# A change to a kernel

A Trainium2 kernel in raw Bass. Each change is traced through the code before it is run; then its result is given, and at the end why.

## The inputs

From the reference program:

~~~python
D_MODEL = 1024
BATCH = 1
SEQ = 1024
DEPTH = 2
DEC_BATCH = 8
DEC_SEQ = 16
PAST_LEN = 512
CHUNK = 64
QBLOCK = 128
EPS = 1e-6
NEG = -1e30
CONV_W = 256
CONV_K = 3
MLA_HEADS = 4
Q_LORA = 256
KV_LORA = 128
QK_NOPE = 128
QK_ROPE = 64
V_HEAD = 128
MLA_W = MLA_HEADS * V_HEAD
MLA_THETA = 10000.0
MLA_SCALE = (QK_NOPE + QK_ROPE) ** -0.5
SWA_HEADS = 4
SWA_KV_HEADS = 2
SWA_G = SWA_HEADS // SWA_KV_HEADS
SWA_HD = 64
SWA_W = SWA_HEADS * SWA_HD
WINDOW = 128
SWA_CACHE = WINDOW - CHUNK
SWA_THETA = 150000.0
D_MIX = CONV_W + MLA_W + SWA_W
IN_SIZES = (CONV_W, CONV_W, CONV_W, CONV_W,
            Q_LORA, KV_LORA, QK_ROPE, MLA_W,
            SWA_HEADS * SWA_HD, SWA_KV_HEADS * SWA_HD, SWA_KV_HEADS * SWA_HD, SWA_W)
D_IN = sum(IN_SIZES)
kernel_name = "hybrid_stream_conv_mla_swasink_step"
_drawn_inputs = setup_inputs
def setup_inputs(seed: int = 0) -> dict:
    key = jax.random.key(seed)
    ks = jax.random.split(key, 21)
    def nrm(k, shape, scale):
        return jax.random.normal(k, shape, jnp.float32) * scale
    return {
        "x_prompt": nrm(ks[0], (BATCH, SEQ, D_MODEL), 1.0),
        "x_sample": nrm(ks[1], (DEC_BATCH, DEC_SEQ, D_MODEL), 1.0),
        "c_prompt": nrm(ks[2], (BATCH, D_MODEL), 1.0),
        "c_sample": nrm(ks[3], (DEC_BATCH, D_MODEL), 1.0),
        "cache_conv": nrm(ks[4], (DEPTH, DEC_BATCH, CONV_K - 1, CONV_W), 1.0),
        "cache_mla_ckv": nrm(ks[5], (DEPTH, DEC_BATCH, PAST_LEN, KV_LORA), 1.0),
        "cache_mla_krope": nrm(ks[6], (DEPTH, DEC_BATCH, PAST_LEN, QK_ROPE), 1.0),
        "cache_swa_k": nrm(ks[7], (DEPTH, DEC_BATCH, SWA_CACHE, SWA_KV_HEADS, SWA_HD), 1.0),
        "cache_swa_v": nrm(ks[8], (DEPTH, DEC_BATCH, SWA_CACHE, SWA_KV_HEADS, SWA_HD), 1.0),
        "norm_g": 1.0 + nrm(ks[9], (DEPTH, D_MODEL), 0.05),
        "w_mod": nrm(ks[10], (DEPTH, D_MODEL, 3 * D_MODEL), D_MODEL ** -0.5),
        "b_mod": nrm(ks[11], (DEPTH, 3 * D_MODEL), 0.01),
        "w_in": nrm(ks[12], (DEPTH, D_MODEL, D_IN), D_MODEL ** -0.5),
        "conv_w": nrm(ks[13], (DEPTH, CONV_K, CONV_W), CONV_K ** -0.5),
        "q_norm_g": 1.0 + nrm(ks[14], (DEPTH, Q_LORA), 0.05),
        "kv_norm_g": 1.0 + nrm(ks[15], (DEPTH, KV_LORA), 0.05),
        "w_uq": nrm(ks[16], (DEPTH, Q_LORA, MLA_HEADS * (QK_NOPE + QK_ROPE)), Q_LORA ** -0.5),
        "w_ukv": nrm(ks[17], (DEPTH, KV_LORA, MLA_HEADS * (QK_NOPE + V_HEAD)), KV_LORA ** -0.5),
        "swa_sink": nrm(ks[18], (DEPTH, SWA_HEADS), 1.0),
        "w_out": nrm(ks[19], (DEPTH, D_MIX, D_MODEL), D_MIX ** -0.5),
        "final_norm_g": 1.0 + nrm(ks[20], (D_MODEL,), 0.05),
    }
def setup_inputs(seed=0):
    import zlib
    import numpy as np
    out = dict(_drawn_inputs(seed))
    spreads = {}
    factors = {'cache_mla_krope': 3.418, 'q_norm_g': 8.0, 'swa_sink': 8.0}
    for name, (base, spread) in spreads.items():
        noise = np.random.default_rng([zlib.crc32(name.encode()), seed]).standard_normal(out[name].shape)
        drawn = base * np.exp(spread * noise) if base else spread * noise
        out[name] = __import__('jax').numpy.asarray(drawn.astype(out[name].dtype))
    for name, factor in factors.items():
        out[name] = (out[name] * factor).astype(out[name].dtype)
    return out
~~~

## The kernel

This version passes the check below. Parts that the changes do not touch are left out, as marked.

~~~python
import numpy as np
import concourse.bass as bass
from concourse import mybir
F32 = mybir.dt.float32
F32R = mybir.dt.float32r
BF16 = mybir.dt.bfloat16
ACT = mybir.ActivationFunctionType
ALU = mybir.AluOpType
AX = mybir.AxisListType
P = 128
D = 1024
KD = D // P
DEPTH = 2
SEQ, NB, TS = 1024, 8, 16
NTOK = SEQ + NB * TS
TILES = NTOK // P
ST = TILES - 1
PAST = 512
BLK = 384
# ... lines 20 to 24 left out
MLA_SCALE = (128 + 64) ** -0.5
# ... lines 26 to 28 left out
KV_KR, Q_LAT, M_G0, M_G1, S_Q, SK_SV, S_G, CV_H, CV_C, CV_B, CV_G = range(11)
PAIRS = [(1280, 192), (1024, 256), (1472, 256), (1728, 256), (1984, 256), (2240, 256), (2496, 256),
         (0, 256), (512, 256), (256, 256), (768, 256)]
NIN, NOUT = 2 * len(PAIRS), KD
WHOLE = 2
NWHOLE = 2 * WHOLE
SEVENS = len(PAIRS) - WHOLE
T3, B11, B21, T2, T1, T4, B22, B12 = range(8)
UNITS = 8
RING_SLOTS = 4
S3, S1, S2, S4 = range(4)
ORDER_B = (6, 7, 2, 3, 4, 5, 0, 1)
NSUM = NIN + 2 * NOUT
NDONE = NWHOLE + 2 * NOUT
# ... lines 43 to 49 stand in the diff
    loads = [("in", i) for i in range(2, len(PAIRS))] + [("uq", 0), ("ukv", 0)]
# ... lines 51 to 66 left out
V_G, V_BMOD, V_QG, V_KVG, V_CONV, V_ROWS = 0, 8, 32, 34, 35, 41
# ... lines 68 to 144 left out
SCALAR_STEPS = steps(SCALAR_ORDER, range(0, HEADS * NBLK, 2), [n for n in range(NUNITS) if COPIER[n] == 0])
# ... lines 146 to 152 stand in the diff
    def at(self, layer, k):
        return layer * self.per + k + self.first
class Lane:
    def __init__(self, eng, layer, own=None):
        self.eng, self.layer, self.own, self.count = eng, layer, own, {}
    def link(self, ins, sig=None):
        sig = sig or self.own
        ins.then_inc(sig.sem, 1)
        begun = sig.per - sig.first if self.layer == -1 else 0
        self.count[sig.name] = self.count.get(sig.name, begun) + 1
        self.eng.wait_ge(sig.sem, sig.at(self.layer, self.count[sig.name]))
def build(nc, io):
    H_AT, X_AT, G_AT, RAW_AT, SPL_AT, TAB_AT, ZT_AT, N_AT, SM_AT = (
        0, 73728, 115200, 152064, 168448, 184832, 194048, 203424, 221856)
    base = -(-nc.sbuf_base // 32) * 32
    def at(name, off, shape, dt=F32):
        return nc.alloc_sbuf_tensor_at(name, shape, dt, offset=base + off)
# ... lines 170 to 177 left out
    krT = at("krT", X_AT + 18432, [P, NTOK])
    sqT = at("sqT", X_AT + 23040, [P, 2, NTOK])
    skT = at("skT", X_AT + 32256, [P, NTOK])
    sv = at("sv", X_AT + 36864, [P, TILES, P])
    ckv_c = [at(f"ckv_c{i}", a, [P, 2, 4, P]) for i, a in enumerate((X_AT, X_AT + 32256))]
    mix = at("mix", G_AT, [P, KD, NTOK])
# ... lines 184 to 198 left out
    mg = at("mg", X_AT + 23040, [P, 4, NTOK])
# ... lines 200 to 215 left out
    tab = at("tab", TAB_AT, [P, 2, NTOK])
    qas = at("qas", ZT_AT + 2048, [P, NB, 64])
    rot = at("rot", ZT_AT, [P, NTOK])
# ... lines 219 to 250 left out
    vec = sm("vec", [P, V_ROWS])
# ... lines 252 to 256 left out
    p16 = at("p16", mixed_at, [P, BLK])
    p167 = at("p167", mixed_at + 4 * BLK, [P, BLK])
# ... lines 259 to 264 left out
    state = sm("state", [P, 2, 2 + 2 * NB])
# ... lines 266 to 286 left out
    psum = nc.alloc_psum_tensor("psum", [P, 8, 512], F32)
# ... lines 288 to 291 left out
    mg_kept = nc.dram_tensor("gate_scratch", (P, 4, NTOK), F32).ap()
    def sg(name, per=0, first=0):
        return Signal(nc, name, per, first)
# ... lines 295 to 297 left out
    tab_in = sg("rope_table_landed", 16 * 3, 16)
# ... lines 299 to 332 left out
    u_used = sg("weight_unit_used", UNITS * SEVENS)
    p1_mm = sg("first_product_summed", SEVENS)
# ... lines 335 to 347 stand in the diff
    qsq_T = sg("query_squares_turned", 3)
# ... lines 349 to 432 left out
    def b3(t):
        return t.rearrange("p (n t) -> p n t", t=BLK)
# ... lines 435 to 441 left out
    QUADS = [(0, 32), (32, 0), (64, 96), (96, 64)]
    def w_slot(c):
        return c % 2 if c < NIN else (0, 1, 2, 3, 4, 5, 0, 1, 2, 3)[c - NIN]
    def w_views(c, last, load=None):
# ... lines 446 to 450 left out
        pair = c // 2
# ... lines 452 to 455 left out
        if pair in (S_Q, S_G):
# ... lines 457 to 460 left out
    def unit_view(p, u, last):
# ... lines 462 to 464 left out
        if p in (S_Q, S_G):
            return s, count, raw[:, s, ks, :].rearrange("p k (a g d) -> p k g a d", a=2, g=2)[:, :, j]
        return s, count, raw[:, s, ks, j * P:(j + 1) * P]
    def as_unit(p, w):
# ... lines 469 to 474 stand in the diff
        g = GROUP_OF[j]
# ... lines 476 to 508 left out
    with nc.Block() as block:
        @block.sync
        def _(sp):
# ... lines 512 to 532 left out
            def layer(L, last):
# ... lines 534 to 575 left out
                        sp.dma_start(raw[:, slot, 0:6, :], src).then_inc(sem, 16)
# ... lines 577 to 582 stand in the diff
                        sp.wait_ge(qa_mm.sem, qa_mm.at(lane.layer, HEADS * NBLK))
# ... lines 584 to 589 left out
                    sp.dma_start(ckv_c[s][:], io["cache_mla_ckv"][L, b]).then_inc(mlc_in[b].sem, 16)
# ... lines 591 to 604 stand in the diff
                            sp.dma_start(sv_half[i][64:128, 0:w, :], sv[0:64, 4 * i + 1:4 * i + 1 + w, :])\
                                .then_inc(svh_in.sem, 16)
                sp.wait_ge(pv_p.sem, pv_p.at(lane.layer, 5))
                for i in range(2):
                    sp.dma_start(sv_s[i][0:CH], io["cache_swa_v"][L, i]).then_inc(sws_in.sem, 16)
                    for j in range(4):
                        b = 4 * i + j
                        sp.dma_start(sv_s[i][CH:OWN_KEYS, j, :], sv[TS * b:TS * b + TS, ST, :]).then_inc(sws_in.sem, 16)
# ... lines 613 to 618 left out
                sp.dma_start(io["mla_kropeT"][L], krT[0:64, :]).then_inc(outs.sem, 16)
                sp.dma_start(io["swa_kT"][L], skT[:, SEQ - CH:NTOK]).then_inc(outs.sem, 16)
                sp.dma_start(io["swa_v"][L], sv[:, ST - 1:TILES, :]).then_inc(outs.sem, 16)
                sp.wait_ge(z_dve.sem, z_dve.at(lane.layer, 2 * CV_B + 1))
                sp.dma_start(io["conv_stateT"][L], state[:]).then_inc(outs.sem, 16)
# ... lines 624 to 630 stand in the diff
                place = {step: n for n, step in enumerate(TENSOR_STEPS)}
# ... lines 632 to 655 left out
                for k in range(KD):
                    sp.wait_ge(z_dve.sem, z_dve.at(lane.layer, NIN + k + 1))
# ... lines 658 to 660 left out
                for j, k in enumerate(ORDER_B):
                    sp.wait_ge(z_dve.sem, z_dve.at(lane.layer, NIN + NOUT + j + 1))
# ... lines 663 to 681 left out
        def _(pool):
# ... lines 683 to 750 left out
            def first_root(n):
                pool.wait_ge(s_mean.sem, n + 1)
                ts = slice(3 * n, 3 * n + 3)
# ... lines 754 to 761 left out
        def _(pe):
# ... lines 763 to 843 left out
            def layer(L, last):
# ... lines 845 to 968 left out
                def area_products(w, toks, bank, start, stop):
                    w_h, w_l = unit_hi[w % RING_SLOTS], unit_lo[w % RING_SLOTS]
                    t_h, t_l = toks
                    for k in range(4):
                        for i, (w_, h) in enumerate(((w_h, t_h), (w_l, t_h), (w_h, t_l))):
                            mm = pe.matmul(psum[:, bank, 0:BLK], w_[:, k, :], h[:, k, :],
                                           start=(start and k == 0 and i == 0), stop=(stop and k == 3 and i == 2))
                    return mm
                def seven(p, then):
# ... lines 978 to 980 left out
                    def summed(i):
                        if n == 0:
                            pe.wait_ge(tok_lo.sem, tok_lo.at(lane.layer, i + 1))
                        lo_part = toksum_lo[i][:]
                        if i < 2:
                            return toksum_hi[i][:], lo_part
                        return (h_hi if i == S2 else h_lo)[:, 0:4, blk(1)], lo_part
                    def plain(half, b):
                        ks = slice(4 * half, 4 * half + 4)
                        return h_hi[:, ks, blk(b)], h_lo[:, ks, blk(b)]
                    pe.wait_ge(z_dve.sem, z_dve.at(lane.layer, 2 * p - 1))
                    unit(T3)
                    area_products(T3, summed(S3), 1, True, True).then_inc(u_used.sem, 1)
                    then("T3")
                    unit(B11)
                    area_products(B11, plain(0, 0), 0, True, True).then_inc(p1_mm.sem, 1)
                    then("P1")
                    area_products(B11, plain(0, 2), 2, True, False).then_inc(u_used.sem, 1)
# ... lines 999 to 1002 left out
                    pe.wait_ge(p1_c.sem, p1_c.at(lane.layer, n + 1))
                    area_products(B21, plain(1, 0), 0, True, True).then_inc(u_used.sem, 1)
                    then("B21")
                    pe.wait_ge(z_dve.sem, z_dve.at(lane.layer, 2 * p))
                    unit(T2)
                    area_products(T2, summed(S2), 4, True, True).then_inc(u_used.sem, 1)
                    then("T2")
                    unit(T1)
                    area_products(T1, summed(S1), 3, True, True).then_inc(u_used.sem, 1)
                    then("T1")
                    unit(T4)
                    pe.wait_ge(shared.sem, shared.at(lane.layer, 2 * n + 1))
# ... lines 1015 to 1025 stand in the diff
                if L == 0:
                    layer_0_in()
# ... lines 1028 to 1064 left out
                def turn_values(n):
                    if n:
                        pe.wait_ge(svt_c.sem, svt_c.at(lane.layer, n))
                    else:
                        pe.wait_ge(z_dve.sem, z_dve.at(lane.layer, 2 * SK_SV + 2))
                        pe.wait_ge(q_ok.sem, q_ok.at(lane.layer, 1))
                    for i in range(4 if n < 2 else 1):
                        mm = pe.transpose(psum[:, 7, tile(i)], svT[:, tile(4 * n + i)], ident[:])
                    mm.then_inc(svt_T.sem, 1)
                def with_latents(after):
                    if after == "B11":
                        raw_turn(0)
                    elif after == "B21":
                        raw_turn(1)
                    elif after == "T2":
                        squares_turn(2)
                        raw_turn(2)
# ... lines 1082 to 1088 stand in the diff
                        turn_latents(2)
                        sample_query_spread()
                for p in range(WHOLE, SK_SV):
                    seven(p, lambda after: None)
                seven(SK_SV, with_latents)
                def local_scores(t):
                    if t:
                        pe.wait_ge(expd_p.sem, expd_p.at(lane.layer, t))
                    else:
                        pe.wait_ge(roped.sem, roped.at(lane.layer, 4))
# ... lines 1099 to 1122 left out
                def local_turn(t):
                    pe.wait_ge(probs_ok_p.sem, probs_ok_p.at(lane.layer, t + 1))
                    if t:
                        pe.wait_ge(gated_p.sem, gated_p.at(lane.layer, t))
                    for h in range(HEADS):
                        w = P if t < ST else OWN_KEYS
                        mm = pe.transpose(local_t[0:w, h // 2, P * (h % 2):P * (h % 2) + P], probs_p[t % 2][:, h, 0:w],
                                          ident[:])
                    mm.then_inc(turned_p.sem, 1)
                def local_weigh(t):
# ... lines 1133 to 1158 left out
                def query_weights(k):
# ... lines 1160 to 1164 left out
                        mm = pe.matmul(psum[:, 6 + k, tile(h)], w_uqT[:, h, tile(k)], w_ukT[:, h, :], start=True, stop=True)
# ... lines 1166 to 1180 stand in the diff
                            if t < ST:
# ... lines 1182 to 1188 stand in the diff
                for p in range(S_G, len(PAIRS)):
                    seven(p, with_local(2 * (p - S_G)))
                query_weights(0)
                query_weights(1)
                def ring_free(step):
                    what, m = RING[RING.index(step) - 4]
                    if what == "rope":
                        pe.wait_ge(roped.sem, roped.at(lane.layer, 4 + m + 1))
# ... lines 1197 to 1199 left out
                def q_rope(m):
                    n, j = divmod(m, 2)
                    if m == 0:
                        pe.wait_ge(up_lo.sem, up_lo.at(lane.layer, 1))
                        pe.wait_ge(z_dve.sem, z_dve.at(lane.layer, NIN - 1))
                    elif m == 3:
                        pe.wait_ge(z_dve.sem, z_dve.at(lane.layer, NIN))
# ... lines 1207 to 1380 left out
        def _(act):
# ... lines 1382 to 1404 left out
            def first_modulate(lane, n, q):
# ... lines 1406 to 1408 left out
                for k in (2 * q, 2 * q + 1) if n == NBLK - 1 or (n, q) in BY_SCALAR else (2 * q + 1,):
                    to = x[:, k, cols] if n == NBLK - 1 else first_tokens(n, slice(k, k + 1))[:, 0]
                    ins = act.activation(to, x[:, k, cols], ACT.Identity, bias=mod[:, 0, k, 0:1],
                                         scale=amul[:, k, 0:1])
# ... lines 1413 to 1418 left out
            def modulate(lane, n, half):
# ... lines 1420 to 1422 left out
                for k in range(4 * half, 4 * half + 4):
                    at_ = scaled[:, k, cols] if n == NBLK - 1 else tok[2 * n + half][:, k % 4, :]
                    ins = act.activation(at_, at_, ACT.Identity, bias=mod[:, 0, k, 0:1],
                                         scale=amul[:, k, 0:1])
# ... lines 1427 to 1475 left out
            def layer(L, last):
# ... lines 1477 to 1483 left out
                def rotate(src, pick, sig):
                    for i, (a, b) in enumerate(QUADS):
                        ins = act.activation(pick(rot[a:a + 32, :]), src[b:b + 32], ACT.Copy)
                        lane.link(ins, sig if i == 3 else None)
                def chunk(c):
                    pair, j = divmod(c, 2)
# ... lines 1490 to 1492 left out
                    else:
                        act.wait_ge(z_whole.sem, z_whole.at(lane.layer, c - NWHOLE + 1))
                        if j:
                            act.wait_ge(u_used.sem, u_used.at(lane.layer, UNITS * (pair - WHOLE) + UNITS))
                    if pair in (KV_KR, Q_LAT) and (pair, j) != (KV_KR, 1):
                        k = {2: 1, 3: 7}[c]
                        lane.link(act.activation(b3(mix[:, k, :]), z, ACT.Square), z_act)
                    elif (pair, j) == (KV_KR, 1):
                        if L:
                            act.wait_ge(x_out_a.sem, x_out_a.at(lane.layer, 0))
                            act.wait_ge(x_out_b.sem, x_out_b.at(lane.layer, 0))
# ... lines 1504 to 1515 stand in the diff
                    elif pair in (M_G0, M_G1):
                        lane.link(act.activation(b3(mg_at(pair, j)), z, ACT.Tanh, scale=0.5), z_act)
                    elif pair == CV_G:
                        act.wait_ge(z_dve.sem, z_dve.at(lane.layer, 2 * CV_B + 2))
# ... lines 1520 to 1523 left out
                def local_copy(t):
                    act.wait_ge(turned_p.sem, turned_p.at(lane.layer, t + 1))
                    if t >= 2:
                        act.wait_ge(pv_p.sem, pv_p.at(lane.layer, t - 1))
                    w = P if t < ST else OWN_KEYS
                    lane.link(act.activation(pT_p[t % 2][0:w], local_t[0:w], ACT.Copy), copied_p)
                    if t == ST - 1:
                        act.wait_ge(sws_in.sem, sws_in.at(lane.layer, 16 * (3 + NB)))
                        lane.link(act.activation(sk_s[:, :, CH:], skT[:, SEQ:NTOK].rearrange("p (b t) -> p b t", t=TS),
                                                 ACT.Copy))
                        lane.link(act.activation(sq_s[:].rearrange("p b (g t) -> p b g t", g=2),
                                                 sqT[:, :, SEQ:NTOK].rearrange("p g (b t) -> p b g t", t=TS), ACT.Copy), own_k)
                def local_exps(t):
                    s = 2 + t % 2
                    act.wait_ge(negmax_p.sem, negmax_p.at(lane.layer, t + 1))
                    if t >= 2:
                        act.wait_ge(turned_p.sem, turned_p.at(lane.layer, t - 1))
                    for h in range(HEADS):
                        w = P if t < ST else OWN_KEYS
                        act.activation(probs_p[t % 2][:, h, 0:w], local_s[:, h // 2, P * (h % 2):P * (h % 2) + w], ACT.Exp,
                                       bias=nmax[:, s, h:h + 1], scale=SWA_SCALE, accum_out=psum_p[:, s, h:h + 1])
                    lane.link(act.activation(esink[:, s, :], esink[:, s, :], ACT.Exp), expd_p)
                def unit_split(p, w):
# ... lines 1547 to 1549 left out
                    if w in (T3, T1, T2, T4):
                        act.wait_ge(w_sum.sem, w_sum.at(lane.layer, 4 * (p - WHOLE) + (T3, T1, T2, T4).index(w) + 1))
                        src, to = unit_sum[s][:], unit_hi[s][:]
                    else:
# ... lines 1554 to 1556 left out
                        if n + w >= RING_SLOTS:
                            act.wait_ge(u_used.sem, u_used.at(lane.layer, n + w - RING_SLOTS + 1))
                        else:
                            act.wait_ge(z_done.sem, z_done.at(lane.layer, 2 * Q_LAT + (1 if w == B11 else 2)))
                    lane.link(act.activation(to, src, ACT.Copy), u_hi)
                def sum_split(i):
                    act.wait_ge(tok_sum.sem, tok_sum.at(lane.layer, 4))
                    if i in (S2, S4):
# ... lines 1565 to 1570 stand in the diff
                    if n:
                        act.wait_ge(z_whole.sem, z_whole.at(lane.layer, 2 * n))
                    lane.link(act.activation(p16[:], psum[:, 0, 0:BLK], ACT.Copy), p1_c)
# ... lines 1574 to 1583 left out
                def values_copy(n):
                    w = 4 if n < 2 else 1
                    act.wait_ge(svt_T.sem, svt_T.at(lane.layer, n + 1))
                    lane.link(act.activation(sv[:, 4 * n:4 * n + w, :],
                                             psum[:, 7, 0:P * w].rearrange("p (t c) -> p t c", c=P), ACT.Copy),
                              svt_c)
                def latents_back(n):
                    act.wait_ge(lat_T.sem, lat_T.at(lane.layer, n + 1))
                    cols = slice(4 * P * n, min(4 * P * (n + 1), NTOK))
                    lane.link(act.activation(ckvT[:, cols], psum[:, 6 + n % 2, 0:cols.stop - cols.start], ACT.Copy,
                                             scale=vec[:, V_KVG:V_KVG + 1]), lat_c)
# ... lines 1595 to 1620 left out
                sum_split(S2)
                for p in range(WHOLE, len(PAIRS)):
                    t = 2 * (p - S_G)
                    if p > WHOLE and 2 * p - 1 in ACT_CHUNKS:
# ... lines 1625 to 1661 stand in the diff
                            turned_copy(n)
                    elif t >= 0:
                        local_exps(t + 1)
                    unit_split(p + 1, B21)
# ... lines 1666 to 1673 left out
                act.wait_ge(z_dve.sem, z_dve.at(lane.layer, NIN))
                def turn_query(m):
                    act.wait_ge(qr_mm.sem, qr_mm.at(lane.layer, m + 1))
                    act.wait_ge(roped.sem, roped.at(lane.layer, max(4, m + 2)))
# ... lines 1678 to 1682 left out
                def exps(j):
# ... lines 1684 to 1688 left out
                    scale = q_scale[:, 0, g["idx"]:g["idx"] + 1] if g["kind"] == "mla_p" else MLA_SCALE
# ... lines 1690 to 1828 left out
        def _(dve):
# ... lines 1830 to 1969 left out
            def layer(L, last):
# ... lines 1971 to 1974 left out
                stt = lambda *a, sig=None: lane.link(dve.scalar_tensor_tensor(*a), sig)
                ts = lambda *a, sig=None: lane.link(dve.tensor_scalar(*a), sig)
                cp = lambda *a, sig=None: lane.link(dve.tensor_copy(*a), sig)
# ... lines 1978 to 1989 left out
                def per_sample(ap):
                    return ap[:, SEQ:NTOK].rearrange("p (b t) -> p b t", t=TS)
# ... lines 1992 to 1997 left out
                def local_maxima(t):
                    s = 2 + t % 2
                    dve.wait_ge(score_p.sem, score_p.at(lane.layer, t + 1))
                    w = P if t < ST else OWN_KEYS
                    lane.link(dve.tensor_reduce(smax[:, s, :].rearrange("p (a h) -> p a h", a=2),
                                                local_s.rearrange("p a (h w) -> p a h w", h=2)[:, :, :, 0:w], AX.X, ALU.max))
                    stt(nmax[:, s, :], smax[:, s, :], -SWA_SCALE, nsink[:, t // ST], ALU.mult, ALU.min)
                    tt(esink[:, s, :], nmax[:, s, :], sink[:, t // ST], ALU.add, sig=negmax_p)
                def local_normalise(t):
                    s = 2 + t % 2
                    dve.wait_ge(expd_p.sem, expd_p.at(lane.layer, t + 1))
                    tt(psum_p[:, s, :], psum_p[:, s, :], esink[:, s, :], ALU.add)
                    lane.link(dve.reciprocal(rinv[:, s, :], psum_p[:, s, :]))
                    w = P if t < ST else OWN_KEYS
                    p = probs_p[t % 2][:, :, 0:w]
                    tt(p, p, spread(rinv[:, s, :], w), ALU.mult, sig=probs_ok_p)
                def local_gate(t):
                    dve.wait_ge(pv_p.sem, pv_p.at(lane.layer, t + 1))
                    dve.wait_ge(score_p.sem, score_p.at(lane.layer, min(t + 2, TILES)))
                    for kv, half in enumerate(HALVES):
                        out = mix[half, 6:8, tile(t)]
                        stt(out, local_v[half, :].rearrange("p (g t) -> p g t", g=2), 0.5, out, ALU.mult, ALU.mult,
                            sig=gated_p if kv else None)
# ... lines 2021 to 2026 left out
                def take(c):
                    pair, j = divmod(c, 2)
# ... lines 2029 to 2031 left out
                    elif j:
                        dve.wait_ge(u_used.sem, u_used.at(lane.layer, UNITS * (pair - WHOLE) + UNITS))
                    if c in ACT_CHUNKS:
                        dve.wait_ge(z_act.sem, z_act.at(lane.layer, ACT_CHUNKS.index(c) + 1))
# ... lines 2036 to 2039 left out
                    elif pair == Q_LAT:
                        ts(b3(cq[:, j, :]), z, vec[:, V_QG + j:V_QG + j + 1], None, ALU.mult, sig=z_dve)
                    elif pair in (M_G0, M_G1):
                        m = b3(mg_at(pair, j))
                        stt(m, m, 1.0, z, ALU.add, ALU.mult, sig=z_dve)
# ... lines 2045 to 2054 stand in the diff
                    elif pair == CV_H:
                        dve.wait_ge(lat_T.sem, lat_T.at(lane.layer, 3))
                        cp(b3(mix[:, j, :]), z, sig=z_dve)
                    elif pair == CV_C:
                        up, us = u[:, j, 0:2 + SEQ], u[:, j, 2 + SEQ:].rearrange("p (b t) -> p b t", t=TS + 2)
# ... lines 2060 to 2069 left out
                    elif pair == CV_B:
                        tt(b3(mix[:, j, :]), z, b3(mix[:, j, :]), ALU.mult, sig=z_dve)
                    else:
                        r = (rot, svT)[j]
# ... lines 2074 to 2099 stand in the diff
                                dve.wait_ge(mq_h.sem, mq_h.at(lane.layer, k + 1))
# ... lines 2101 to 2106 stand in the diff
                    tt(tok[0][:], tok[3][:], tok[0][:], ALU.subtract, sig=tok_sum)
                    tt(tok[1][:], tok[1][:], tok[0][:], ALU.subtract, sig=tok_sum)
                def sum_rest(i):
                    dve.wait_ge(tok_hi.sem, tok_hi.at(lane.layer, i + 1))
                    hi = toksum_hi[i][:] if i < 2 else (h_hi if i == S2 else h_lo)[:, 0:4, blk(1)]
                    tt(toksum_lo[i][:], tok[(2, 3, 0, 1)[i]][:], hi.bitcast(F32), ALU.subtract, sig=tok_lo)
                def unit_rest(p, w):
# ... lines 2114 to 2117 left out
                    if w == T1:
                        dve.wait_ge(w_sum.sem, w_sum.at(lane.layer, 4 * (p - WHOLE) + 3))
                    elif w == T2:
                        dve.wait_ge(w_sum.sem, w_sum.at(lane.layer, 4 * (p - WHOLE) + 4))
# ... lines 2122 to 2126 left out
                def bank(b):
                    return psum[:, b, 0:BLK]
                def used(p, w):
                    dve.wait_ge(u_used.sem, u_used.at(lane.layer, UNITS * (p - WHOLE) + w + 1))
                def whole_0(p):
# ... lines 2132 to 2145 stand in the diff
                def whole_3(p):
                    used(p, B22)
                    tt(bank(3), p16[:], bank(3), ALU.add, sig=z_whole)
# ... lines 2149 to 2181 left out
                unit_rest(WHOLE, T3)
                unit_rest(WHOLE, B11)
                unit_rest(WHOLE, B21)
                take(3)
# ... lines 2186 to 2238 stand in the diff
                def rope_query(m):
                    n, j = divmod(m, 2)
                    dve.wait_ge(qr_rot.sem, qr_rot.at(lane.layer, m + 1))
                    rope(qr[:, j, blk(n)], psum[:, rope_bank(m), 0:BLK], tab[:, 0, blk(n)], tab[:, 1, blk(n)], rot[:, blk(m % 3)],
# ... lines 2243 to 2259 left out
                def maxima(j):
# ... lines 2261 to 2268 left out
                    scale = q_scale[:, 1, g["idx"]:g["idx"] + 1] if g["kind"] == "mla_p" else -MLA_SCALE
# ... lines 2270 to 2495 left out
    state, ckv, kr, sk = (got[n].swapaxes(1, -1) for n in ("conv_stateT", "mla_ckvT", "mla_kropeT", "swa_kT"))
# ... lines 2497 to 2504 left out
~~~

## The check

Each version is built for the chip and then run in the instruction-level simulator with its race detector on. The run must end, and the outputs must be finite and agree with the reference within bounds. A version can fail by a data race, a semaphore race, a deadlock, NaN or inf, wrong values, a read of memory that it has not written, or a refusal by the build. The simulator fills memory that was never written with NaN and refuses most reads of bytes that still belong to an earlier tile. The race detector takes semaphore waits and drains, with what follows from them, as order. Queue order serves between TensorE's matmuls and transposes, except in the row-tile case below; on another engine it does not order a compute instruction's write after an earlier compute instruction's read, whatever the distance. It also counts as data races, when nothing orders them, two engines on one PSUM bank and 32-partition quadrant, reads included; two matmuls from different row tiles of one tiling mode into one bank and quadrant; and two Pool instructions in which different Q7 cores both read or both write the same 16 partitions, the cores being counted from each operand's start partition. A wait on an engine's compute instruction covers its earlier compute instructions. Most reads of SBUF or PSUM bytes last written under another tensor's name are refused, padding included.

## Change 1, to the kernel above

~~~diff
--- before.py
+++ after.py
@@ -43,7 +43,8 @@
 NSPLIT = NWHOLE + NOUT + 2
 TILES_A = 6
 COLS_A = TILES_A * P
-ACT_CHUNKS = [c for c in range(NIN) if c // 2 in (KV_KR, Q_LAT, S_Q, S_G, M_G0, M_G1, CV_G) and c or c == 2 * SK_SV]
+ACT_CHUNKS = [c for c in range(1, NIN) if c // 2 in (KV_KR, Q_LAT, S_G, M_G0, M_G1, CV_G)]
+ROPED = (2 * KV_KR + 1, 2 * S_Q, 2 * S_Q + 1, 2 * SK_SV)
 Q_SQUARED = ACT_CHUNKS.index(2 * Q_LAT + 1) + 1
 N_SHIFT_SCALE, N_GATE = 8, 4
 def plan_loads(last):
@@ -146,7 +147,7 @@
 VECTOR_STEPS = steps(VECTOR_ORDER, range(1, HEADS * NBLK, 2), [n for n in range(NUNITS) if COPIER[n] == 1])
 N_STORES = 5
 Y_ENDS = 8
-DVE_STEPS, ACT_STEPS = 251, 58
+DVE_STEPS, ACT_STEPS = 259, 48
 class Signal:
     def __init__(self, nc, name, per, first=0):
         self.sem, self.per, self.name, self.first = nc.alloc_semaphore(name), per, name, first
@@ -335,13 +336,14 @@
     p1_c = sg("first_product_copied", SEVENS)
     shared = sg("shared_product_taken", 2 * SEVENS)
     z_whole = sg("chunk_completed_by_vector", 2 * SEVENS)
-    mg_out = sg("latent_gates_stored", 16 * 2)
+    mg_out = [sg(f"latent_gates_stored{i}", 16) for i in range(2)]
     mg_in = sg("latent_gates_landed", 16)
     z_done = sg("chunk_summed", NDONE, 1)
     z_act = sg("chunk_read_by_scalar", len(ACT_CHUNKS))
     z_dve = sg("chunk_read_by_vector", NSUM, 1)
     roped = sg("rope_done", 4 + 2 * NBLK)
-    kr_rot = sg("key_rope_rotated", 1)
+    halves_in = sg("swapped_rope_halves_landed", 16 * 4 * len(ROPED))
+    tap_0 = sg("convolution_begun_by_scalar", 2)
     raw_T = sg("raw_latents_turned", 3)
     raw_c = sg("raw_latents_copied", 3)
     lat_sq = sg("latent_squares_summed", 1)
@@ -469,6 +471,8 @@
         return w[:].rearrange("p k (a d) -> p k a d", a=2) if p in (S_Q, S_G) else w[:]
     def mg_at(pair, j):
         return mg[:, (2 if pair == M_G1 else 0) + j, :]
+    def rope_rows(c):
+        return {2 * KV_KR + 1: krT[:], 2 * SK_SV: skT[:]}[c] if c // 2 != S_Q else sqT[:, c % 2, :]
     def w_rest(c, view):
         return w_hi[1][:, :, 64:128] if c == 2 * KV_KR + 1 else view(w_lo[w_slot(c)])
     def job_width(j):
@@ -577,6 +581,12 @@
                 def rope_table(which, used):
                     sp.wait_ge(roped.sem, roped.at(lane.layer, used))
                     sp.dma_start(tab[:], io["c_rope"][which]).then_inc(tab_in.sem, 16)
+                def swap_halves(c):
+                    sp.wait_ge(z_dve.sem, z_dve.at(lane.layer, c + 1))
+                    if ROPED.index(c):
+                        sp.wait_ge(roped.sem, roped.at(lane.layer, ROPED.index(c)))
+                    for a, b in QUADS:
+                        sp.dma_start(rot[a:a + 32, :], rope_rows(c)[b:b + 32, :]).then_inc(halves_in.sem, 16)
                 def cache(b):
                     s = b % 2
                     if b == 0:
@@ -591,14 +601,19 @@
                 for x_ in loads[:len(PAIRS) - 2]:
                     load(x_)
                     if x_ == ("in", M_G1):
+                        swap_halves(2 * KV_KR + 1)
                         rope_table(1, 1)
                     elif x_ == ("in", M_G1 + 1):
                         sp.wait_ge(z_dve.sem, z_dve.at(lane.layer, 2 * M_G0 + 2))
-                        sp.dma_start(mg_kept[:, 0:2], mg[:, 0:2]).then_inc(mg_out.sem, 16)
+                        sp.dma_start(mg_kept[:, 0:2], mg[:, 0:2]).then_inc(mg_out[0].sem, 16)
                     elif x_ == ("in", M_G1 + 2):
                         sp.wait_ge(z_dve.sem, z_dve.at(lane.layer, 2 * M_G1 + 2))
-                        sp.dma_start(mg_kept[:, 2:4], mg[:, 2:4]).then_inc(mg_out.sem, 16)
+                        sp.dma_start(mg_kept[:, 2:4], mg[:, 2:4]).then_inc(mg_out[1].sem, 16)
+                    elif x_ == ("in", S_G):
+                        swap_halves(2 * S_Q)
+                        swap_halves(2 * S_Q + 1)
                     elif x_ == ("in", CV_H):
+                        swap_halves(2 * SK_SV)
                         sp.wait_ge(svt_c.sem, svt_c.at(lane.layer, 3))
                         for i, w in enumerate((4, 3)):
                             sp.dma_start(sv_half[i][0:64, 0:w, :], sv[64:128, 4 * i:4 * i + w, :]).then_inc(svh_in.sem, 16)
@@ -624,7 +639,8 @@
                 sp.wait_ge(pv_p.sem, pv_p.at(lane.layer, TILES))
                 rope_table(0, 4)
                 sp.wait_ge(u_used.sem, u_used.at(lane.layer, UNITS * SEVENS))
-                sp.wait_ge(mg_out.sem, mg_out.at(lane.layer, 32))
+                for i in range(2):
+                    sp.wait_ge(mg_out[i].sem, mg_out[i].at(lane.layer, 16))
                 sp.dma_start(mix[:, 2:6, :], mg_kept).then_inc(mg_in.sem, 16)
                 sp.wait_ge(conv_ok.sem, conv_ok.at(lane.layer, 1))
                 sp.dma_start(w_uv[:], io["w_uv"][L]).then_inc(w_uv_in.sem, 16)
@@ -1015,11 +1031,11 @@
                     area_products(T4, plain(1, 1), 1, True, True).then_inc(u_used.sem, 1)
                     then("T4")
                     unit(B22)
+                    area_products(B22, plain(1, 2), 5, True, False)
+                    then("B22")
                     pe.wait_ge(shared.sem, shared.at(lane.layer, 2 * n + 2))
-                    area_products(B22, summed(S4), 3, True, True)
+                    area_products(B22, summed(S4), 3, True, True).then_inc(u_used.sem, 1)
                     then("P3")
-                    area_products(B22, plain(1, 2), 5, True, False).then_inc(u_used.sem, 1)
-                    then("B22")
                     unit(B12)
                     area_products(B12, plain(0, 2), 5, False, True).then_inc(u_used.sem, 1)
                     then("B12")
@@ -1082,7 +1098,7 @@
                     elif after == "T4":
                         squares_turn(0)
                         squares_turn(1)
-                    elif after == "B22":
+                    elif after == "P3":
                         turn_latents(0)
                         turn_latents(1)
                     elif after == "B12":
@@ -1166,15 +1182,23 @@
                     mm.then_inc(mq_mm.sem, 1)
                 def with_local(t):
                     def then(after):
-                        if t == 0 and after in ("T3", "P1", "B11"):
-                            turn_values(("T3", "P1", "B11").index(after))
+                        if t == 0 and after in ("B11", "block 2", "B21"):
+                            turn_values(("B11", "block 2", "B21").index(after))
+                        elif t == 0 and after == "T2":
+                            local_scores(0)
+                        elif t == 0 and after == "P3":
+                            local_turn(0)
+                            local_scores(1)
+                        elif t == 0 and after == "B12":
+                            local_weigh(0)
+                        elif t == 0:
+                            return
                         elif after == "P1":
                             local_turn(t - 1)
                         elif after == "block 2":
-                            if t:
-                                local_weigh(t - 1)
+                            local_weigh(t - 1)
                             local_scores(t)
-                        elif after == "T1":
+                        elif after == "T4":
                             local_turn(t)
                         elif after == "P3":
                             local_weigh(t)
@@ -1182,7 +1206,7 @@
                                 local_scores(t + 1)
                             else:
                                 turned(0)
-                        elif after == "B22" and t == ST:
+                        elif after == "B12" and t == ST:
                             turned(1)
                             turned(2)
                     return then
@@ -1504,12 +1528,6 @@
                         act.wait_ge(lo_h.sem, lo_h.at(lane.layer, 2))
                         for a, half in enumerate(HALVES):
                             lane.link(act.activation(b3(krT[half]), z[HALVES[1 - a]], ACT.Copy), z_act if a else None)
-                        act.wait_ge(z_dve.sem, z_dve.at(lane.layer, c + 1))
-                        rotate(krT, lambda r: r, kr_rot)
-                    elif (pair, j) in ((SK_SV, 0), (S_Q, 0), (S_Q, 1)):
-                        n = {(S_Q, 0): 1, (S_Q, 1): 2, (SK_SV, 0): 3}[(pair, j)]
-                        act.wait_ge(roped.sem, roped.at(lane.layer, n))
-                        rotate(z, b3, z_act)
                     elif pair == S_G:
                         act.wait_ge(lat_acc.sem, lat_acc.at(lane.layer, 1))
                         lane.link(act.activation(b3(mix[:, 6 + j, :]), z, ACT.Tanh, scale=0.5), z_act)
@@ -1565,6 +1583,12 @@
                         act.wait_ge(z_done.sem, z_done.at(lane.layer, 2 * Q_LAT + 2))
                     to = toksum_hi[i][:] if i < 2 else (h_hi if i == S2 else h_lo)[:, 0:4, blk(1)]
                     lane.link(act.activation(to, tok[(2, 3, 0, 1)[i]][:], ACT.Copy), tok_hi)
+                def conv_tap_0(j):
+                    act.wait_ge(z_dve.sem, z_dve.at(lane.layer, 2 * CV_C + j + 1))
+                    us = u[:, j, 2 + SEQ:].rearrange("p (b t) -> p b t", t=TS + 2)
+                    y, w = mix[:, j, :], vec[:, V_CONV + j:V_CONV + j + 1]
+                    lane.link(act.activation(y[:, 0:SEQ], u[:, j, 0:SEQ], ACT.Copy, scale=w))
+                    lane.link(act.activation(y[:, SEQ:].rearrange("p (b t) -> p b t", t=TS), us[:, :, 0:TS], ACT.Copy, scale=w), tap_0)
                 def first_product(p):
                     n = p - WHOLE
                     act.wait_ge(p1_mm.sem, p1_mm.at(lane.layer, n + 1))
@@ -1625,37 +1649,46 @@
                         chunk(2 * p - 1)
                     if p == S_G:
                         latents_back(2)
-                        values_copy(0)
+                    first_product(p)
+                    if p == CV_C + 1:
+                        conv_tap_0(1)
                     if t >= 2:
                         local_copy(t - 1)
-                    first_product(p)
-                    if p == S_G:
-                        values_copy(1)
                     unit_split(p, T2)
-                    if p == WHOLE:
-                        sum_split(S4)
                     unit_split(p, T1)
                     if p == SK_SV:
                         latent_copies(0)
                     elif p == S_G:
-                        values_copy(2)
+                        values_copy(0)
                     unit_split(p, T4)
-                    if t >= 0:
+                    if p == S_G:
+                        values_copy(1)
+                    elif t >= 2:
                         local_exps(t)
                     if p == SK_SV:
                         latent_copies(1)
                     unit_split(p, B22)
+                    if p == WHOLE:
+                        sum_split(S4)
+                    if p == S_G:
+                        values_copy(2)
                     unit_split(p, B12)
                     if p == SK_SV:
                         latent_copies(2)
                     if t == ST:
                         query_parts()
-                    if t >= 0:
+                    if t >= 2:
                         local_copy(t)
+                    elif t == 0:
+                        local_exps(0)
                     unit_split(p + 1, T3)
-                    unit_split(p + 1, B11)
                     if 2 * p in ACT_CHUNKS:
                         chunk(2 * p)
+                    unit_split(p + 1, B11)
+                    if p == CV_C:
+                        conv_tap_0(0)
+                    if t == 0:
+                        local_copy(0)
                     if t == ST:
                         act.wait_ge(pv_p.sem, pv_p.at(lane.layer, TILES))
                         for n in range(3):
@@ -2045,10 +2078,8 @@
                     elif pair == SK_SV and j == 1:
                         cp(b3(svT[:]), z, sig=z_dve)
                     elif pair in (SK_SV, S_Q):
-                        dve.wait_ge(tab_in.sem, tab_in.at(lane.layer, 16))
-                        dve.wait_ge(mg_out.sem, mg_out.at(lane.layer, 16 if pair == S_Q else 32))
-                        out = skT[:] if pair == SK_SV else sqT[:, j, :]
-                        tt(b3(out), z, b3(tab[:, 0, :]), ALU.mult, sig=z_dve)
+                        dve.wait_ge(mg_out[pair == SK_SV].sem, mg_out[pair == SK_SV].at(lane.layer, 16))
+                        cp(b3(rope_rows(c)), z, sig=z_dve)
                     elif pair == S_G:
                         g = b3(mix[:, 6 + j, :])
                         stt(g, g, 1.0, z, ALU.add, ALU.mult, sig=z_dve)
@@ -2074,26 +2105,13 @@
                         stt(b3(r[:]), b3(r[:]), 1.0, z, ALU.add, ALU.mult, sig=z_dve)
                 def work(c):
                     pair, j = divmod(c, 2)
-                    if pair in (SK_SV, S_Q) and (pair, j) != (SK_SV, 1) or (pair, j) == (KV_KR, 1):
-                        out = {KV_KR: krT[:], SK_SV: skT[:], S_Q: sqT[:, j, :]}[pair]
-                        if pair == KV_KR:
-                            dve.wait_ge(tab_in.sem, tab_in.at(lane.layer, 0))
-                            dve.wait_ge(kr_rot.sem, kr_rot.at(lane.layer, 1))
-                            tt(out, out, tab[:, 0, :], ALU.mult)
+                    if c in ROPED:
+                        out, n = rope_rows(c), ROPED.index(c)
+                        dve.wait_ge(tab_in.sem, tab_in.at(lane.layer, 16 if n else 0))
+                        dve.wait_ge(halves_in.sem, halves_in.at(lane.layer, 64 * (n + 1)))
+                        tt(out, out, tab[:, 0, :], ALU.mult)
                         tt(rot[:], rot[:], tab[:, 1, :], ALU.mult)
                         tt(out, out, rot[:], ALU.add, sig=roped)
-                    elif pair == CV_C:
-                        up, us = u[:, j, 0:2 + SEQ], u[:, j, 2 + SEQ:].rearrange("p (b t) -> p b t", t=TS + 2)
-                        y = mix[:, j, :]
-                        for i in range(3):
-                            w = vec[:, V_CONV + 2 * i + j:V_CONV + 2 * i + j + 1]
-                            for out, in_ in ((y[:, 0:SEQ], up[:, i:i + SEQ]), (per_sample(y), us[:, :, i:i + TS])):
-                                if i == 0:
-                                    ts(out, in_, w, None, ALU.mult)
-                                else:
-                                    stt(out, in_, w, out, ALU.mult, ALU.add)
-                        cp(state[:, j, 0:2], up[:, SEQ:SEQ + 2])
-                        cp(state[:, j, 2:].rearrange("p (b t) -> p b t", t=2), us[:, :, TS:TS + 2])
                     elif pair == CV_G:
                         if j:
                             for k in range(2):
@@ -2101,6 +2119,16 @@
                                 tt(mq_lo[:, k], psum[:, 6 + k, :].rearrange("p (h c) -> p h c", h=HEADS),
                                    mq_hi[:, k].bitcast(F32), ALU.subtract, sig=mq_l)
                         stt(mix[:, j, :], (rot, svT)[j][:], 0.5, mix[:, j, :], ALU.mult, ALU.mult, sig=conv_ok if j else None)
+                def conv_tap(j, i):
+                    if i == 1:
+                        dve.wait_ge(tap_0.sem, tap_0.at(lane.layer, j + 1))
+                    up, us = u[:, j, 0:2 + SEQ], u[:, j, 2 + SEQ:].rearrange("p (b t) -> p b t", t=TS + 2)
+                    y, w = mix[:, j, :], vec[:, V_CONV + 2 * i + j:V_CONV + 2 * i + j + 1]
+                    for out, in_ in ((y[:, 0:SEQ], up[:, i:i + SEQ]), (per_sample(y), us[:, :, i:i + TS])):
+                        stt(out, in_, w, out, ALU.mult, ALU.add)
+                    if i == 2:
+                        cp(state[:, j, 0:2], up[:, SEQ:SEQ + 2])
+                        cp(state[:, j, 2:].rearrange("p (b t) -> p b t", t=2), us[:, :, TS:TS + 2])
                 def token_sums():
                     tt(tok[3][:], tok[2][:], tok[3][:], ALU.add, sig=tok_sum)
                     tt(tok[2][:], tok[0][:], tok[2][:], ALU.subtract, sig=tok_sum)
@@ -2132,14 +2160,18 @@
                     used(p, B21)
                     dve.wait_ge(p1_c.sem, p1_c.at(lane.layer, p - WHOLE + 1))
                     tt(bank(0), p16[:], bank(0), ALU.add)
+                def share_7(p):
+                    used(p, T3)
+                    dve.wait_ge(p1_c.sem, p1_c.at(lane.layer, p - WHOLE + 1))
+                    tt(p167[:], p16[:], bank(1), ALU.add, sig=shared)
                 def share_6(p):
                     used(p, T2)
+                    tt(p167[:], p167[:], bank(4), ALU.add)
                     tt(p16[:], p16[:], bank(4), ALU.add)
-                    tt(p167[:], p16[:], bank(1), ALU.add, sig=shared)
                 def share_5(p):
                     used(p, T1)
-                    tt(bank(4), p167[:], bank(3), ALU.add)
-                    tt(p16[:], p16[:], bank(3), ALU.add, sig=shared)
+                    tt(p16[:], p16[:], bank(3), ALU.add)
+                    tt(bank(4), p167[:], bank(3), ALU.add, sig=shared)
                 def whole_1(p):
                     used(p, T4)
                     tt(bank(1), p167[:], bank(1), ALU.add, sig=z_whole)
@@ -2186,53 +2218,69 @@
                 sum_rest(S2)
                 for p in range(WHOLE, len(PAIRS)):
                     t = 2 * (p - S_G)
+                    if t >= 2:
+                        local_normalise(t - 1)
+                    if p == CV_B + 1:
+                        conv_tap(1, 2)
                     if p > WHOLE:
                         take(2 * p - 1)
                         if p == SK_SV + 1:
+                            work(2 * SK_SV)
                             query_norm()
-                        work(2 * p - 1)
-                        if p == S_G + 1:
-                            local_gate(0)
+                    share_7(p)
+                    if p == CV_C + 1:
+                        conv_tap(0, 1)
                     unit_rest(p, T2)
+                    if p == S_Q + 1:
+                        work(2 * S_Q)
                     unit_rest(p, T1)
                     unit_rest(p, T4)
+                    if t >= 2:
+                        local_gate(t - 1)
+                        local_maxima(t)
+                    whole_0(p)
+                    if p == CV_C + 1:
+                        conv_tap(0, 2)
+                    if t >= 2:
+                        local_normalise(t)
+                    elif t == 0:
+                        local_maxima(0)
+                    share_6(p)
+                    unit_rest(p, B22)
                     if p == WHOLE:
                         sum_rest(S4)
-                    if t >= 0:
-                        if t:
-                            local_gate(t - 1)
-                        local_maxima(t)
-                    whole_0(p)
-                    if t >= 0:
-                        local_normalise(t)
-                    share_6(p)
-                    unit_rest(p, B22)
                     if p == SK_SV:
                         dve.wait_ge(raw_c.sem, raw_c.at(lane.layer, 3))
                         query_squares(0, 2)
+                    share_5(p)
                     unit_rest(p, B12)
-                    share_5(p)
                     if p == SK_SV:
                         latent_mean()
                     whole_1(p)
+                    if t == 0:
+                        local_normalise(0)
+                    if p == S_Q + 1:
+                        work(2 * S_Q + 1)
                     if t == ST:
                         query_parts()
-                        local_gate(t)
+                    take(2 * p)
                     unit_rest(p + 1, T3)
-                    unit_rest(p + 1, B11)
                     if p == SK_SV:
                         latent_norm()
                         query_mean()
-                    take(2 * p)
-                    if 0 < t < ST:
+                    whole_3(p)
+                    if t >= 2:
                         local_gate(t)
                     if 0 <= t < ST:
                         local_maxima(t + 1)
-                    whole_3(p)
+                    unit_rest(p + 1, B11)
+                    if t == 0:
+                        local_gate(0)
+                    if p == CV_B:
+                        conv_tap(1, 1)
                     unit_rest(p + 1, B21)
-                    if 0 <= t < ST:
-                        local_normalise(t + 1)
-                    work(2 * p)
+                    if p > CV_B:
+                        work(2 * p)
                 take(NIN - 1)
                 work(NIN - 1)
                 dve.wait_ge(tab_in.sem, tab_in.at(lane.layer, 32))
~~~

### Trace

1. The hunks, in order.
 - Constants: S_Q and SK_SV leave `ACT_CHUNKS`. `ROPED` = (1, 8, 9, 10) is new.
 - `DVE_STEPS` 251→259, `ACT_STEPS` 58→48.
 - Signals: `mg_out` is split in two. `kr_rot` is removed; `halves_in` (256 a layer) and `tap_0` (2) are new.
 - `rope_rows` names krT, sqT or skT.
 - Sync: `swap_halves` fills `rot` by four DMAs, called after the loads of M_G1, S_G and CV_H. The gate stores and waits use the split `mg_out`.
 - PE `seven`: the bank 5 product of B22 moves before the bank 3 one. The `then` points move.
 - PE `with_local`: the t = 0 order becomes scores(0), turn(0), scores(1), weigh(0).
 - ACT: rotations are removed, `conv_tap_0` is added, and local and values copies are rescheduled.
 - DVE take/work: S_Q and SK_SV are copied raw. The convolution is split into `conv_tap(j, 1)` and `conv_tap(j, 2)`.
 - DVE shares: `share_7` is new, and 6 and 5 are reordered. The main loop is reordered.

2. Do the step constants agree?
 - DVE roping goes from 2+3·1 = 5 own links to 4·2 = 8, so +3.
 - Convolution goes from 2·8 = 16 to 2·6 = 12, so −4.
 - Shares: `share_6` goes from one own link to two, and `share_7` has none. Over SEVENS = 9 that is +9. 251+3−4+9 = 259.
 - ACT loses four rotations of 3 own links (−12) and gains one own link in each `conv_tap_0` (+2): 58−10 = 48.
 - Both constants hold.

3. Can different increments meet the `halves_in` waits?
 - `work` waits 64, 128, 192 and 256.
 - Swap n > 0 is issued only after `roped.at(lane.layer, ROPED.index(c))`, so the previous 64 have arrived and been consumed.
 - The Trainium skill's DMA page warns that two DMAs in flight on one semaphore blur its intermediate values. Here only the full 64 of each group is awaited. Closed.
 - In-place writes of sqT or skT follow the DMA read through the same wait. Closed.

4. Does the roping chain block?
 - swap(8) needs take(8), at p=4. work(8) is at p=5.
 - swap(9) needs take(9), at the start of p=5, and `roped` 2. work(9) follows whole_1(5).
 - swap(10) needs take(10), after work(9), and the load of pair 7, whose raw slot is presumably the one pair 5 frees in p=5. work(10) is at the start of p=6.
 - No cycle shows there. The place of work(1) is left out, so whether it follows the last split of pair 1 cannot be checked.

5. Is mg stored before it is overwritten? sqT (23040 to 32256) covers mg[0:2], and take(8) waits `mg_out[0]`. skT (32256 to 36864) covers mg[2], and take(10) waits `mg_out[1]`. Closed.

6. Do the shares and the B22 move leave a bank open?
 - T4 writes bank 1 after `shared` 2n+1, now signalled by `share_7`, the reader of bank 1.
 - The B22 sum writes bank 3 after `shared` 2n+2, signalled by the last instruction of `share_5`. Both reads of bank 3 precede it.
 - Bank 5 is written earlier, but still after `z_dve.at(lane.layer, 2 * p)`, i.e. take(2p−1). Closed.

7. Local attention at t = 0: which banks?
 - `seven` occupies banks 0 to 5 (0, 1, 2, 3, 4, 5 in its calls), which leaves 6 and 7. The definitions of local_s, local_t and local_v are left out.
 - local_s and local_t each index 2×256 columns, which together fill both banks, so local_v must share columns with one of them.
 - `local_gate` waits `score_p` of t+2, a wait that makes sense if local_v shares a bank with the scores.
 - Old order: weigh(t) (which needs the copy) precedes scores(t+1). gate(0) came after normalise(1), hence after exps(1).
 - New order at "P3": `local_turn(0)` then `local_scores(1)`. Meanwhile ACT `local_copy(0)` waits only `turned_p` 1 and reads local_t.
 - On DVE, maxima(1) precedes gate(0), and normalise(1) now follows it. ACT exps(1) waits only `negmax_p` 2. Nothing printed orders exps(1) reading local_s against gate(0) reading local_v.
 - If those share a bank and quadrant, as the counting suggests, this is a PSUM conflict. The Trainium skill's PSUM page counts read against read too. It is likely, but it rests on unseen views.

8. Convolution taps, first read and write.
 - take(16) is at the end of p=8, then ACT `conv_tap_0(0)` waits `z_dve` 17. DVE `conv_tap(0, 1)` at p=9 waits `tap_0` 1, and `conv_tap(0, 2)` follows whole_0.
 - take(18) multiplies mix[:, 0] after both. Closed.
 - For j=1: take(17) starts p=9 and `conv_tap_0(1)` follows `first_product` at p=9. `conv_tap(1, 1)` is at the end of p=9 and `conv_tap(1, 2)` at the start of p=10, before take(19). For mix this closes too.

9. Who else depends on the place of the convolution?
 - Its last part writes `state[:, j, 0:2]` and `state[:, j, 2:]`. Sync stores it: `sp.wait_ge(z_dve.sem, z_dve.at(lane.layer, 2 * CV_B + 1))`, then `sp.dma_start(io["conv_stateT"][L], state[:])`.
 - With CV_B = 9 the wait asks for 19 takes, that is take(0) to take(18). Does take(18) still follow both state writes?
 - Old code: p=9 ran take(17), then work(17), which wrote state[:, 1], and take(18) later. Covered.
 - New code: at p=9 take(18) is issued as `take(2*p)`. Then come unit_rest(10, T3), whole_3(9), gate(6), maxima(7), unit_rest(10, B11), `conv_tap(1, 1)` and unit_rest(10, B21). Only at p=10, after normalise(7), does `conv_tap(1, 2)` copy into state[:, 1].
 - The signal therefore comes before the write, and no increment after the write is awaited.

10. Does another wait on sync cover it?
 - The earlier printed one is `pv_p` 5: weigh(4), issued by PE at "P3" of p=8, before the write. `outs` is a completion signal of the stores.
 - `pv_p` TILES comes after the store in the queue. Lines 613 to 618 are left out. The printed wait is the only one naming this data.
 - The DMA read of state[:, 1] and the DVE copies into it are thus unordered, in both layers. For layer 0 the DMA may even read bytes not yet written.

11. Remaining: `rot` is reused by the CV_G tanh only after `z_dve` 2*CV_B+2, well past work(10). The local calls 0 to 8 each occur once on every engine.

12. Forecast. The store of state[:, 1], waiting on take(18) while `conv_tap(1, 2)` writes it at p=10, is the plainest fault. The order is missing on every schedule. The bank sharing of step 7 would be met earlier and is of the same class. An unwritten read is a possible other face of the first fault, ranked below the race. A data race is expected.

Verdict before the run: it fails with a data race (chance of passing: 5 in 100).

### Result

The version failed with a data race.

~~~text
PsumBankConflict: PSUM bank conflict (core 0): Activation READ(psum) and the earlier PE WRITE(psum) both use PSUM bank 6, partitions 0-31, and nothing orders them: the earlier instruction is PE instruction #1103 and engine Activation is only synchronized with PE instructions through #1098.
Prior Instruction I-2199 :  PE Matmult out=[dt.float32@psum_set+3200:[[4096, 64], [1, 128]]] in=[dt.float32@skT_59_set+64:[[1152, 64], [1, 128]], dt.float32@sqT_58_set+1280:[[2304, 64], [1, 64]]] start_tensor_calc=True stop_tensor_calc=True tile_size=(64, 64) tile_position=(0, 0) 
Current Instruction I-8457 : ACT Activation wait:S[prompt_local_probs_turned]>=1 out=[dt.float32@pT_p0_149_set:[[512, 128], [1, 512]]] in=[dt.float32@psum_set+3328:[[4096, 128], [512, 2], [1, 256]], 0, 1, 0] func=ActivationFunctionType.Copy  update:S[prompt_local_turned_copied]++1
~~~

## Trying a fix

ACT's local_copy(0), `pT_p0` from `psum_set+3328`, reads bank 6 from column 256. PE #1103 writes bank 6 from column 128 for the second query tile: local_scores(1). At "P3" it follows local_turn(0), whose `turned_p` is all the copy awaits (#1098). Weigh before scores, as in the steady loop, must return; that also keeps weigh(0) off maxima(1).
Step 7 raised these banks but settled on exps(1) against gate(0), also open. `local_gate(0)` moreover multiplies mix rows 6 and 7, while take(13) prepares row 7 only at p = 7. Placing it after normalise(1) and take(13) orders both; merely preceding maxima(1) would not. Step 9's state store must await take(19), which follows `conv_tap(1, 2)`.

~~~diff
--- before.py
+++ after.py
@@ -635,5 +635,5 @@
                 sp.dma_start(io["swa_kT"][L], skT[:, SEQ - CH:NTOK]).then_inc(outs.sem, 16)
                 sp.dma_start(io["swa_v"][L], sv[:, ST - 1:TILES, :]).then_inc(outs.sem, 16)
-                sp.wait_ge(z_dve.sem, z_dve.at(lane.layer, 2 * CV_B + 1))
+                sp.wait_ge(z_dve.sem, z_dve.at(lane.layer, 2 * CV_B + 2))
                 sp.dma_start(io["conv_stateT"][L], state[:]).then_inc(outs.sem, 16)
                 sp.wait_ge(pv_p.sem, pv_p.at(lane.layer, TILES))
@@ -1189,7 +1189,7 @@
                         elif t == 0 and after == "P3":
                             local_turn(0)
-                            local_scores(1)
                         elif t == 0 and after == "B12":
                             local_weigh(0)
+                            local_scores(1)
                         elif t == 0:
                             return
@@ -2228,4 +2228,6 @@
                             work(2 * SK_SV)
                             query_norm()
+                        if p == S_G + 1:
+                            local_gate(0)
                     share_7(p)
                     if p == CV_C + 1:
@@ -2275,6 +2277,4 @@
                         local_maxima(t + 1)
                     unit_rest(p + 1, B11)
-                    if t == 0:
-                        local_gate(0)
                     if p == CV_B:
                         conv_tap(1, 1)
~~~

Scores(1) now follows the copied probabilities and weigh(0), while normalise(1) puts exps(1) before gate(0), and take(13) supplies its second gate row. PE's turn(1) still waits for `gated_p`. The state store follows both halves. No step count changes. Maxima(1) waits longer, but the printed ACT work before copy(0) needs nothing after it on DVE, so no cycle shows. Left-out waits, and later parts of the large reordering that the first stop hid, are the remaining risk. Chance of passing: 73 in 100.

The patched version passed the check.

The pass bears out the new order of `local_weigh(0)` and `local_scores(1)`, whose wait for the copy lies in left-out lines. It cures the conflict, giving up scores(1) at "P3" alongside the copy. The gate and store hunks were not tested alone. "Step 9's state store must await take(19)" is unproven: lines 613 to 618 are left out, so that wait may only add order. The patched version was not run on a chip.

## Why change 1 failed

The deciding rule is the check's: two engines on one PSUM bank and 32-partition quadrant need an order, whatever their columns. Before the change, `local_weigh(0)` stood between turn(0) and scores(1), and likely held PE until the copy was done.

On a chip, the Trainium skill's PSUM page says, a TensorE write overlapping a ScalarE read there raises PSUM_COLLISION even at disjoint columns, with mostly wrong reads, so harm comes when the two overlap.

The trace in hindsight. The forecast was right, but mainly by a cause that no run showed: steps 9, 10 and 12 put the `state` store first. Step 7 reached banks 6 and 7, and wrote turn(0), scores(1) and copy(0) side by side, but tested exps(1) against gate(0) instead. That pair is a likely second conflict, which the patched version orders through normalise(1) and its wait for `expd_p` 2. Step 7 did not ask whether gate(0) came before take(13), and step 11 counted the local calls without placing them against the takes. ACT's chunk(13) writes the tanh into mix row 7 and take(13) then rewrites the row from it, so a gate(0) ahead of take(13) would leave its tile of that row wrong, whether it ran before or after the tanh.

Step 9, "no increment after the write is awaited", step 10, "thus unordered, in both layers", and step 12, "missing on every schedule", say more than the print allows. Lines 613 to 618, just before the stores, are left out and may hold an order, and the patched version changed the store wait together with the rest, so its pass does not show that the race existed. Step 4 guessed at the raw slot, and step 7 at local_v's place.

To carry over. When matmuls are moved in a schedule that shares PSUM banks, list each other engine's reads and writes of the same bank and quadrant, other columns included, and find the wait that orders each of them against the moved matmul.
